# Transformer layer: gated convolution, differential attention, top-two routed expert feed-forward

A Trainium2 kernel in Tile, and a series of changes to it. Each change is traced through the code, then its result is given.

The kernel takes 512 tokens of width 1024 through an input projection, a gated causal convolution, differential attention, an output projection and a feed-forward over 32 experts. Projection weights stream through `ws` and are split into a high and a low fp32r part, so that `mm3` uses three matmuls per product; the generator `stream()` issues most of these while queued chains fill in the work of the vector, scalar and GpSimd engines. Experts run in 16 pairs, with 64 token slots per expert: `index` turns a one-hot matrix into row numbers, indirect DMAs fetch rows of `hrow` and gates of `crow`, and `combine` adds the results into `y` through a selection matmul. Expert weights pass through 16 ring slots of 8 KiB and one more in `moe`, and a runtime loop handles experts with more than 64 tokens. Semaphore waits are derived from the tiles that each instruction reads and writes, and a tile takes over a slot once the last access of the slot's former tile is done.

## The inputs

The reference program's inputs, by name, type and shape:

~~~text
x: float32 [1, 512, 1024]
attn_norm_g: float32 [1, 1024]
w_in: float32 [1, 1024, 3072]
conv_w: float32 [1, 3, 512]
conv_out_g: float32 [1, 512]
q_norm_g: float32 [1, 64]
k_norm_g: float32 [1, 64]
lambda_q1: float32 [1, 64]
lambda_k1: float32 [1, 64]
lambda_q2: float32 [1, 64]
lambda_k2: float32 [1, 64]
attn_subln_g: float32 [1, 128]
w_out: float32 [1, 1024, 1024]
ffn_norm_g: float32 [1, 1024]
w_router_group: float32 [1, 1024, 4]
w_router_expert: float32 [1, 1024, 32]
w_exp_gate: float32 [1, 4, 8, 1024, 512]
w_exp_up: float32 [1, 4, 8, 1024, 512]
w_exp_down: float32 [1, 4, 8, 512, 1024]
~~~

## The kernel

This version passes the check below.

~~~python
import math
from contextlib import ExitStack
import concourse.bass as bass
import concourse.tile as tile
from concourse import mybir
from concourse._compat import with_exitstack
F32 = mybir.dt.float32
F32R = mybir.dt.float32r
F16 = mybir.dt.float16
BF = mybir.dt.bfloat16
I32 = mybir.dt.int32
AF = mybir.ActivationFunctionType
OP = mybir.AluOpType
AX = mybir.AxisListType
P = 128
D = 1024
S = 512
NT = S // P
KD = D // P
NG = 4
NEG = 8
NE = NG * NEG
FE = 512
SLOTS = 64
NH = 4
HD = 64
EPS = 1e-6
LAM0 = 0.8 - 0.6 * math.exp(0.0)
RING = 16
MORE = 1
NONE = 2047
PAIRS = NE // 2
@with_exitstack
def layer(ctx: ExitStack, tc: tile.TileContext, x, attn_norm_g, w_in, conv_w, conv_out_g,
          q_norm_g, k_norm_g, lambda_q1, lambda_k1, lambda_q2, lambda_k2, attn_subln_g, w_out,
          ffn_norm_g, w_router_group, w_router_expert, w_exp_gate, w_exp_up, w_exp_down, out):
    nc = tc.nc
    V, A, T = nc.vector, nc.scalar, nc.tensor
    cons = ctx.enter_context(tc.tile_pool(name="cons", bufs=1))
    ring = ctx.enter_context(tc.tile_pool(name="ring", bufs=RING))
    ps_cm = tc.tile_pool(name="ps1", bufs=1, space=bass.MemoryType.PSUM)
    psum = ps_cm.__enter__()
    BANKS = {"A": 2, "K": 2, "S": 2, "T": 1, "O": 1}
    ctx.enter_context(tc.manual_schedule())
    def bank(tag, name, shape=(P, 512)):
        return psum.tile(list(shape), F32, name=name, tag=tag, bufs=BANKS[tag])
    def rtile(name, shape, dt=F32):
        return ring.tile(list(shape), dt, name=name, tag="w")
    def bc(ap, n):
        return ap.to_broadcast(n)
    c1_cm = tc.tile_pool(name="c1", bufs=1, reuse_waits="tile")
    c1 = c1_cm.__enter__()
    ws_cm = tc.tile_pool(name="ws", bufs=2, side="right", reuse_waits="tile")
    ws = ws_cm.__enter__()
    pt_cm = tc.tile_pool(name="pt", bufs=1, reuse_waits="tile")
    pt = pt_cm.__enter__()
    pq_cm = tc.tile_pool(name="pq", bufs=1, reuse_waits="tile")
    pq = pq_cm.__enter__()
    tiles = []
    for b in range(3):
        for kk in range(4):
            tiles.append((w_in, 2 * kk, 2, 1536 + 512 * b, 512))
    for e in range(4):
        for part in (0, 2, 1):
            tiles.append((w_in, 0, 8, 512 * part + P * e, P))
    JS = (0, 2, 1, 3)
    for jj in JS:
        tiles.append((w_out, 2 * jj, 2, 0, 512))
    for jj in range(4):
        tiles.append((w_out, 2 * jj, 2, 512, 512))
    N_IN, N_H1, N_END = 24, 28, 30
    raws, his, los = {}, {}, {}
    n_loaded = [0]
    def load_w(n):
        while n_loaded[0] <= min(n, len(tiles) - 1):
            i = n_loaded[0]
            n_loaded[0] += 1
            w, k0, nk, c0, ncol = tiles[i]
            raws[i] = ws.tile([P, nk, ncol], F32, name="raw", tag="raw", bufs=3)
            nc.sync.dma_start(raws[i], w[0].rearrange("(k p) f -> p k f", p=P)[:, k0:k0 + nk, c0:c0 + ncol])
    def split_w(i):
        if i < N_END:
            _, k0, nk, c0, ncol = tiles[i]
            his[i] = ws.tile([P, nk, ncol], F32R, name="whi", tag="whi")
            los[i] = ws.tile([P, nk, ncol], F32R, name="wlo", tag="wlo")
            A.activation(his[i], raws[i], AF.Copy)
            if i < 4:
                split_lo(i)
            else:
                add(chain(True), 0 if i < 12 else 2, split_lo, i, key=("lo", i))
    def split_lo(i):
        V.tensor_sub(los[i], raws.pop(i), his[i].bitcast(F32))
        load_w(i + 3)
    def split(hi, lo, raw):
        A.activation(hi, raw, AF.Copy)
        V.tensor_sub(lo, raw, hi.bitcast(F32))
    def mm3(o, lh, ll, rh, rl, start, stop):
        T.matmul(o, lh, rh, start=start, stop=False)
        T.matmul(o, lh, rl, start=False, stop=False)
        T.matmul(o, ll, rh, start=False, stop=stop)
    A.preload_act_table_set("natural_log_exp_and_others")
    y = cons.tile([P, NT, D], F32, name="y")
    xr = x[0].rearrange("(c p) d -> p c d", p=P)
    ga = pq.tile([8, P], F32, name="ga")
    nc.sync.dma_start(ga, attn_norm_g.rearrange("o (k p) -> (o k) p", p=P))
    for i in range(4):
        nc.sync.dma_start(y[:, :, 256 * i:256 * i + 256], xr[:, :, 256 * i:256 * i + 256])
        if i < 3:
            load_w(i)
    jp = pq.tile([P, P], I32, name="jp")
    nc.gpsimd.iota(jp, pattern=[[1, P]], base=0, channel_multiplier=-1)
    gst = pq.tile([27, P], F32, name="gst")
    G = nc.gpsimd
    G.dma_start(gst[0:4], conv_out_g.rearrange("o (k p) -> (o k) p", p=P))
    G.dma_start(gst[4:16], conv_w.rearrange("o w (k p) -> (o w k) p", p=P))
    G.dma_start(gst[16:17], attn_subln_g)
    for r, g in ((17, q_norm_g), (18, k_norm_g)):
        for h in range(2):
            G.dma_start(gst[r:r + 1, h * HD:(h + 1) * HD], g)
    G.dma_start(gst[19:27], ffn_norm_g.rearrange("o (k p) -> (o k) p", p=P))
    lt = ring.tile([P, 2, 2, HD], F32, name="lt", tag="w")
    for i, l in enumerate((lambda_q1, lambda_k1, lambda_q2, lambda_k2)):
        G.dma_start(lt[:, i // 2, i % 2, :], bass.AP(tensor=l.tensor, offset=l.offset, ap=[[0, P], [1, HD]]))
    wr = ring.tile([P, KD, NG + NE], F32, name="wr", tag="w")
    qk_raw = {b: rtile(f"qk{b}", [P, NT, 512]) for b in range(2)}
    G.dma_start(wr[:, :, 0:NG], w_router_group[0].rearrange("(k p) g -> p k g", p=P))
    G.dma_start(wr[:, :, NG:], w_router_expert[0].rearrange("(k p) g -> p k g", p=P))
    slots = cons.tile([P, SLOTS], F32, name="slots")
    G.iota(slots, pattern=[[1, SLOTS]], base=1, channel_multiplier=0,
           allow_small_or_imprecise_dtypes=True)
    tokcol = cons.tile([P, NT], F32, name="tokcol")
    G.iota(tokcol, pattern=[[P, NT]], base=-NONE, channel_multiplier=1, allow_small_or_imprecise_dtypes=True)
    tok16 = cons.tile([P, NT], F16, name="tok16")
    prio4 = cons.tile([P, NG], F32, name="prio4")
    G.iota(prio4, pattern=[[-1, NG]], base=NG, channel_multiplier=0, allow_small_or_imprecise_dtypes=True)
    prio32 = cons.tile([P, NE], F32, name="prio32")
    G.iota(prio32, pattern=[[-1, NE]], base=NE, channel_multiplier=0, allow_small_or_imprecise_dtypes=True)
    eidx = cons.tile([P, NE], F32, name="eidx")
    G.iota(eidx, pattern=[[1, NE]], base=0, channel_multiplier=0,
           allow_small_or_imprecise_dtypes=True)
    idf = cons.tile([P, P], F32, name="idf")
    V.tensor_scalar(idf, jp, 0.0, None, op0=OP.is_equal)
    eps = cons.tile([P, 1], F32, name="eps")
    V.memset(eps, EPS)
    def rsqrt(dst, src, scale, pool, n, via=None):
        v = pool.tile([P, n], F32, name="rv", bufs=2)
        z = pool.tile([P, n], F32, name="rz", bufs=2)
        V.tensor_scalar(v, src, scale, EPS, op0=OP.mult, op1=OP.add)
        A.activation(z, v, AF.Ln)
        A.activation(z, z, AF.Exp, scale=-0.5)
        V.scalar_tensor_tensor(v, v, -0.5, z, op0=OP.mult, op1=OP.mult)
        V.tensor_mul(v, v, z)
        V.scalar_tensor_tensor(dst, v, 1.5, z, op0=OP.add, op1=OP.mult)
    tick = [0]
    chains = []
    def chain(first=False):
        c = {"items": [], "last": tick[0]}
        chains.insert(0 if first else len(chains), c)
        return c
    def add(c, lag, f, *a, key=None):
        c["items"].append((lag, lambda: f(*a), key))
    def emit(c):
        c["items"].pop(0)[1]()
        c["last"] = tick[0]
    def drain(n):
        for c in list(chains):
            while n and c["items"] and tick[0] - c["last"] >= c["items"][0][0]:
                emit(c)
                n -= 1
            if not c["items"] and c.get("done"):
                chains.remove(c)
    def upto(key):
        for c in chains:
            while any(k == key for _, _, k in c["items"]):
                emit(c)
    def flush():
        for c in chains:
            while c["items"]:
                emit(c)
    def step(g, n=2):
        tick[0] += 1
        drain(n)
        return next(g, 0)
    def fill(n):
        for _ in range(n):
            if step(gen) == 0:
                return
    gT = cons.tile([P, 35], F32, name="gT")
    pg = bank("A", "pg")
    T.transpose(pg[:, 0:8], ga, idf[0:8, 0:8])
    V.tensor_copy(gT[:, 0:8], pg[:, 0:8])
    ssq = cons.tile([P, NT, 2], F32, name="ssq")
    rstd = cons.tile([P, NT], F32, name="rstd")
    xh = [rtile(f"xh{i}", [P, 4, S], F32R) for i in range(2)]
    xl = [rtile(f"xl{i}", [P, 4, S], F32R) for i in range(2)]
    def x_transposed(k):
        p = bank("SSTO"[k % 4], "pxt", (P, NT, P))
        for c in range(NT):
            T.transpose(p[:, c], y[:, c, k * P:(k + 1) * P], idf)
        p = p.rearrange("p a b -> p (a b)")
        h, l = xh[k // 4][:, k % 4], xl[k // 4][:, k % 4]
        A.activation(h, p, AF.Copy, scale=gT[:, k:k + 1])
        V.scalar_tensor_tensor(l, p, gT[:, k:k + 1], h.bitcast(F32), op0=OP.mult, op1=OP.subtract)
    x_transposed(0)
    split_w(0)
    x_transposed(1)
    maskb = pt.tile([P, P], BF, name="maskb")
    idb = pt.tile([P, P], BF, name="idb")
    onesf = pq.tile([P, P], F32, name="onesf")
    blk = pt.tile([P, P], F32, name="blk")
    tri = cons.tile([P, P], BF, name="tri")
    onesb = cons.tile([P, P], BF, name="onesb")
    wrg = c1.tile([P, KD, NG + NE], F32, name="wrg")
    g_sub = cons.tile([P, 1], F32, name="g_sub")
    g_q = cons.tile([P, 1], F32, name="g_q")
    nlam = cons.tile([P, 1], F32, name="nlam")
    le2 = cons.tile([P, 2], F32, name="le2")
    g_conv = gT[:, 8:12]
    g_cw = gT[:, 12:24]
    g_k = gT[:, 26:27]
    def consts_a():
        V.tensor_copy(tok16, tokcol)
        V.tensor_scalar(idb, jp, 0.0, None, op0=OP.is_equal)
        V.tensor_scalar(maskb, jp, 0.0, -3.0e38, op0=OP.is_gt, op1=OP.mult)
        V.tensor_scalar(tri, jp, 0.0, None, op0=OP.is_gt)
        G.memset(onesb, 1.0)
        G.memset(onesf, 1.0)
        G.memset(blk, 0.0)
        G.memset(blk[0:HD, 0:HD], 1.0)
        G.memset(blk[HD:P, HD:P], 1.0)
    def consts_b():
        p = bank("T", "pg2")
        T.transpose(p[:, 0:27], gst, idf[0:27, 0:27])
        V.tensor_copy(gT[:, 8:35], p[:, 0:27])
        V.tensor_scalar(g_sub, gT[:, 24:25], 1.0 - LAM0, None, op0=OP.mult)
        V.tensor_scalar(g_q, gT[:, 25:26], HD ** -0.5, None, op0=OP.mult)
    def consts_c():
        lp = lt[:, :, 0]
        V.tensor_mul(lp, lt[:, :, 0], lt[:, :, 1])
        V.tensor_reduce(le2, lp, axis=AX.X, op=OP.add)
        A.activation(le2, le2, AF.Exp)
        V.tensor_sub(nlam, le2[:, 1:2], le2[:, 0:1])
        V.tensor_scalar(nlam, nlam, LAM0, None, op0=OP.subtract)
        V.tensor_mul(wrg, wr, bc(gT[:, 27:35, None], [P, KD, NG + NE]))
    def x_squares(c):
        scr = pq.tile([P, D], F32, name="scr")
        A.activation(scr, y[:, c], AF.Square, accum_out=ssq[:, c, 0:1])
    rb = pt.tile([P, S], F32, name="rb")
    r2b = pt.tile([P, S], F32, name="r2b")
    vt = []
    dg = []
    stack = {}
    hs = pt.tile([P, 2, NT, 2 * NH], F32, name="hs")
    def rows_diag():
        dg.append(pq.tile([P, NT, P], F32, name="dg"))
        V.tensor_tensor(dg[0], bc(idf[:, None, :], [P, NT, P]), bc(rstd[:, :, None], [P, NT, P]), op=OP.mult)
    def rows_bcast(tag):
        p = bank(tag, "prb", (P, NT, P))
        for c in range(NT):
            T.matmul(p[:, c], onesf, dg[0][:, c], start=True, stop=True)
        p = p.rearrange("p a b -> p (a b)")
        A.activation(rb, p, AF.Copy)
        A.activation(r2b, p, AF.Square)
    def evac_qk(b, p, c):
        q = qk_raw[b][:, c]
        A.activation(q, p, AF.Copy, scale=rstd[:, c:c + 1])
    def squares_qk(b, c):
        sq = pq.tile([P, 512], F32, name="sq", bufs=2)
        A.activation(sq, qk_raw[b][:, c], AF.Square)
        V.tensor_reduce(hs[:, b, c], sq.rearrange("p (h d) -> p h d", d=HD), axis=AX.X, op=OP.add)
    def norm_qk(b):
        f = hs[:, b].rearrange("p c h -> p (c h)")
        rsqrt(f, f, 1.0 / HD, pt, NT * 2 * NH)
    dups = {}
    def dup_qk(b, m):
        d = dups[b, m] = pq.tile([P, NT, 2, HD], F32, name="dup", bufs=2)
        src = qk_raw[b][:, :, m * HD:(m + 1) * HD]
        r = hs[:, b, :, m]
        for s, eng in enumerate((G, V)):
            eng.tensor_tensor(d[:, :, s], src, bc(r[:, :, None], [P, NT, HD]), op=OP.mult)
    banks_t = {}
    def trans_qk(b, m, tag):
        p = banks_t[b, m] = bank(tag, "pst", (P, NT, P))
        d = dups.pop((b, m))
        for c in range(NT):
            T.transpose(p[:, c], d[:, c].rearrange("p a b -> p (a b)"), idf)
    def stack_qk(b, m):
        if (b, 'h') not in stack:
            stack[b, 'h'] = [rtile(f"st{b}h{i}", [P, 4, S], F32R) for i in range(2)]
            if b:
                stack[b, 'l'] = [rtile(f"st{b}l{i}", [P, 4, S], F32R) for i in range(2)]
        p = banks_t.pop((b, m)).rearrange("p a b -> p (a b)")
        h = stack[b, 'h'][m // 4][:, m % 4]
        A.activation(h, p, AF.Copy, scale=g_k if b else g_q)
        if b:
            V.scalar_tensor_tensor(stack[b, 'l'][m // 4][:, m % 4], p, g_k, h.bitcast(F32), op0=OP.mult,
                                   op1=OP.subtract)
        else:
            V.scalar_tensor_tensor(h[HD:P], p[HD:P], g_q[HD:P], h[HD:P].bitcast(F32), op0=OP.mult,
                                   op1=OP.subtract)
    def evac_v(p, c):
        if c == 0:
            vt.append(rtile("v", [P, NT, 512]))
        if c % 2:
            V.tensor_scalar(vt[0][:, c], p, rstd[:, c:c + 1], None, op0=OP.mult)
        else:
            A.activation(vt[0][:, c], p, AF.Copy, scale=rstd[:, c:c + 1])
    def queue_qk(b, banks, tag):
        c = chain()
        for t in range(NT):
            add(c, 0, evac_qk, b, banks[t], t)
        if b:
            add(c, 2, rows_bcast, tag)
        for t in range(NT):
            add(c, 0, squares_qk, b, t)
        add(c, 1, norm_qk, b)
        add(c, 3, dup_qk, b, 0)
        for m in range(2 * NH):
            if m + 1 < 2 * NH:
                add(c, 0, dup_qk, b, m + 1)
            add(c, (10, 6)[b] if m == 0 else 1 - b, trans_qk, b, m, tag)
            add(c, 1 - b, stack_qk, b, m, key=("st", b, m))
    mh, ml = [], []
    conv = {}
    def mixed(j):
        return mh[j // 4][:, j % 4], ml[j // 4][:, j % 4]
    def conv_xc(p, e):
        if not mh:
            mh.extend(rtile(f"mh{i}", [P, 4, S], F32R) for i in range(2))
            ml.extend(rtile(f"ml{i}", [P, 4, S], F32R) for i in range(2))
        conv[e, 'x'] = pc.tile([P, S], F32, name="xc")
        V.tensor_mul(conv[e, 'x'], p, r2b)
    def conv_c(p, e):
        u = conv[e, 'u'] = pc.tile([P, S + 2], F32, name="u")
        G.memset(u[:, 0:2], 0.0)
        V.tensor_mul(u[:, 2:], p, conv[e, 'x'])
    def conv_y(e, i):
        u = conv[e, 'u']
        if i == 0:
            conv[e] = pc.tile([P, S], F32, name="yc", bufs=2)
            V.tensor_scalar(conv[e], u[:, 0:S], g_cw[:, e:e + 1], None, op0=OP.mult)
        elif i < 3:
            V.scalar_tensor_tensor(conv[e], u[:, i:S + i], g_cw[:, 4 * i + e:4 * i + e + 1], conv[e],
                                   op0=OP.mult, op1=OP.add)
        else:
            G.tensor_tensor(conv[e], conv[e], rb, op=OP.mult)
    def conv_b(p, e):
        V.tensor_mul(conv[e], conv[e], p)
        conv[e, 's'] = pc.tile([P, S], F32, name="cs")
        A.activation(conv[e, 's'], conv[e], AF.Square)
    def conv_n(e):
        p = bank("T", "pcn")
        T.matmul(p, blk, conv[e, 's'], start=True, stop=True)
        V.tensor_scalar(conv[e, 's'], p, 1.0 / HD, EPS, op0=OP.mult, op1=OP.add)
        conv[e, 'z'] = pc.tile([P, S], F32, name="cz")
        A.activation(conv[e, 'z'], conv[e, 's'], AF.Ln)
        A.activation(conv[e, 'z'], conv[e, 'z'], AF.Exp, scale=-0.5)
    def conv_r(e, i):
        s, z = conv[e, 's'], conv[e, 'z']
        if i == 0:
            V.scalar_tensor_tensor(s, s, -0.5, z, op0=OP.mult, op1=OP.mult)
        elif i == 1:
            G.tensor_tensor(s, s, z, op=OP.mult)
        elif i == 2:
            V.scalar_tensor_tensor(s, s, 1.5, z, op0=OP.add, op1=OP.mult)
        else:
            V.scalar_tensor_tensor(conv[e], conv[e], g_conv[:, e:e + 1], s, op0=OP.mult, op1=OP.mult)
    def conv_o(e):
        h, l = mixed(e)
        A.activation(h, conv[e], AF.Copy)
        G.tensor_tensor(l, conv[e], h.bitcast(F32), op=OP.subtract)
    ob = []
    def four(b):
        tags = "AAKK" if b % 2 == 0 else "SSTO"
        return [bank(t, f"pq{b}") for t in tags]
    def stream():
        i = 0
        for b in range(3):
            banks = four(b)
            for kk in range(4):
                upto(("lo", i))
                split_w(i + 1)
                for k in range(2):
                    kg = 2 * kk + k
                    for c in range(NT):
                        ts = slice(c * P, (c + 1) * P)
                        mm3(banks[c], xh[kg // 4][:, kg % 4, ts], xl[kg // 4][:, kg % 4, ts],
                            his[i][:, k], los[i][:, k], kg == 0, kg == KD - 1)
                        if b == 2 and kg == KD - 1:
                            evac_v(banks[c], c)
                        yield 1
                    if b == 0 and kg < 6:
                        x_transposed(kg + 2)
                    if b == 0 and 2 <= kg < 6:
                        x_squares(kg - 2)
                    if b == 0 and kg == 5:
                        consts_a()
                        c = chain()
                        add(c, 0, consts_b)
                        add(c, 0, lambda: rsqrt(rstd, ssq[:, :, 0], 1.0 / D, pt, NT), key="rstd")
                        add(c, 0, rows_diag)
                        add(c, 0, consts_c)
                i += 1
            if b == 0:
                upto("rstd")
            if b < 2:
                queue_qk(b, banks, "KS"[b])
        for e in range(4):
            for part in (0, 2, 1):
                p = bank("A", "pcv")
                upto(("lo", i))
                split_w(i + 1)
                for k in range(KD):
                    mm3(p, his[i][:, k], los[i][:, k], xh[k // 4][:, k % 4], xl[k // 4][:, k % 4],
                        k == 0, k == KD - 1)
                    yield 1
                i += 1
                if part == 0:
                    c = chain()
                    add(c, 0, conv_xc, p, e)
                elif part == 2:
                    add(c, 0, conv_c, p, e)
                    for j in range(4):
                        add(c, 0, conv_y, e, j)
                else:
                    add(c, 0, conv_b, p, e)
                    add(c, 6, conv_n, e)
                    add(c, 3, conv_r, e, 0)
                    add(c, 0, conv_r, e, 1)
                    add(c, 3, conv_r, e, 2)
                    add(c, 0, conv_r, e, 3)
                    add(c, 0, conv_o, e, key=("cv", e))
        def out_tile(i, jj, o, first, last):
            for j in range(2):
                if jj < 2:
                    upto(("cv", 2 * jj + j))
                mhj, mlj = mixed(2 * jj + j)
                for c in range(NT):
                    ts = slice(c * P, (c + 1) * P)
                    mm3(o[c], mhj[:, ts], mlj[:, ts], his[i][:, j], los[i][:, j], first and j == 0, last and j == 1)
                    yield 1
        ob.append([bank(t, "po") for t in "KKAA"])
        for n, jj in enumerate(JS):
            upto(("lo", i))
            split_w(i + 1)
            yield from out_tile(i, jj, ob[0], n == 0, n == 3)
            i += 1
        for c in range(NT):
            h_add(c, 0, ob[0][c])
        ob.append([bank(t, "po1") for t in "SSTO"])
        for c in range(NT):
            add(rc, 2, h_transposed, c, 0)
            add(rc, 2, router, c, 0)
        c = chain()
        for j in range(2):
            add(c, 2, split_rest, j)
        for jj in range(2):
            upto(("lo", i))
            split_w(i + 1)
            yield from out_tile(i, jj, ob[1], jj == 0, False)
            i += 1
    gen = stream()
    fill(96)
    units = [(h, i) for h in range(NH) for i in range(NT)]
    att = {}
    ho = {}
    def scores(h, i):
        n = (i + 1) * P
        for b in range(2):
            for m in range(2):
                upto(("st", b, 2 * h + m))
        s = att[h, i] = [bank("S", f"ps{m}") for m in range(2)]
        for m in range(2):
            mm = 2 * (h % 2) + m
            q = stack[0, 'h'][h // 2][:, mm, i * P:(i + 1) * P]
            T.matmul(s[m][:, :n], q, stack[1, 'h'][h // 2][:, mm, :n], start=True, stop=False)
            T.matmul(s[m][:, :n], q, stack[1, 'l'][h // 2][:, mm, :n], start=False, stop=False)
            T.matmul(s[m][:, i * P:n], idb, maskb, start=False, stop=True)
    def softmax_a(h, i):
        n = (i + 1) * P
        s = att[h, i]
        nm = pc.tile([P, 2], F32, name="nm", bufs=2)
        l = pc.tile([P, 2], F32, name="l", bufs=2)
        pp = pc.tile([P, 2, S], F32, name="pp", bufs=2)
        for m in range(2):
            V.tensor_reduce(nm[:, m:m + 1], s[m][:, :n], axis=AX.X, op=OP.max, negate=True)
            A.activation(pp[:, m, :n], s[m][:, :n], AF.Exp, bias=nm[:, m:m + 1], accum_out=l[:, m:m + 1])
        att[h, i] = (pp, l)
    def softmax_b(h, i):
        n = (i + 1) * P
        pp, l = att[h, i]
        if i == 0:
            ho[h, 'c2'] = pc.tile([P, NT, 2], F32, name="hc", bufs=2)
            ho[h, 'c'] = ho[h, 'c2'][:, :, 0]
        rl = ho[h, 'c2'][:, i]
        V.reciprocal(rl, l)
        V.scalar_tensor_tensor(l[:, 1:2], l[:, 0:1], rl[:, 1:2], nlam, op0=OP.mult, op1=OP.mult)
        V.scalar_tensor_tensor(pp[:, 0, :n], pp[:, 1, :n], l[:, 1:2], pp[:, 0, :n], op0=OP.mult, op1=OP.add)
    def a_transposed(h, i):
        pp, _ = att[h, i]
        p = bank("T", "pat", (P, NT, P))
        for c in range(i + 1):
            T.transpose(p[:, c], pp[:, 0, c * P:(c + 1) * P], idf)
        aT = att[h, i] = pc.tile([P, NT, P], F32, name="aT")
        A.activation(aT[:, :i + 1], p[:, :i + 1], AF.Copy)
    def av(h, i):
        aT = att.pop((h, i))
        if i == 0:
            upto(("os", h - 1))
            ho[h] = bank("O", "pav", (P, NT, P))
            ho[h, 'r'] = pc.tile([P, NT], F32, name="ro", bufs=2)
        for c in range(i + 1):
            T.matmul(ho[h][:, i], aT[:, c], vt[0][:, c, h * P:(h + 1) * P], start=(c == 0), stop=(c == i))
    def o_squares(h, i):
        so = pc.tile([P, P], F32, name="so", bufs=2)
        A.activation(so, ho[h][:, i], AF.Square, scale=ho[h, 'c'][:, i:i + 1], accum_out=ho[h, 'r'][:, i:i + 1])
    def o_norm(h):
        rsqrt(ho[h, 'r'], ho[h, 'r'], 1.0 / P, pc, NT)
        V.tensor_mul(ho[h, 'r'], ho[h, 'r'], ho[h, 'c'])
    def o_scale(h):
        on = ho[h, 'n'] = pc.tile([P, NT, P], F32, name="on")
        V.tensor_mul(on, ho[h], bc(ho[h, 'r'][:, :, None], [P, NT, P]))
    def o_transposed(h):
        p = bank("T", "pot", (P, NT, P))
        for i in range(NT):
            T.transpose(p[:, i], ho[h, 'n'][:, i], idf)
        p = p.rearrange("p a b -> p (a b)")
        mhj, mlj = mixed(4 + h)
        A.activation(mhj, p, AF.Copy, scale=g_sub)
        V.scalar_tensor_tensor(mlj, p, g_sub, mhj.bitcast(F32), op0=OP.mult, op1=OP.subtract)
    oc = {}
    def after_av(h, i):
        if i == 0:
            oc[h] = chain()
        add(oc[h], 1, o_squares, h, i)
        if i == NT - 1:
            add(oc[h], 1, o_norm, h)
            add(oc[h], 3, o_scale, h, key=("os", h))
            add(oc[h], 2, o_transposed, h, key=("ot", h))
    upto(("st", 1, 1))
    upto(("st", 1, 7))
    pq_cm.__exit__(None, None, None)
    pc_cm = tc.tile_pool(name="pc", bufs=1, reuse_waits="tile")
    pc = pc_cm.__enter__()
    prev = None
    for u in units:
        scores(*u)
        if prev is not None:
            a_transposed(*prev)
        softmax_a(*u)
        fill(3)
        if prev is not None:
            av(*prev)
            after_av(*prev)
        softmax_b(*u)
        fill(3)
        prev = u
    a_transposed(*prev)
    fill(3)
    av(*prev)
    after_av(*prev)
    fill(18)
    flush()
    pc_cm.__exit__(None, None, None)
    pt_cm.__exit__(None, None, None)
    po_cm = tc.tile_pool(name="po", bufs=1, reuse_waits="tile")
    po = po_cm.__enter__()
    gfb = po.tile([P, D], F32, name="gfb")
    A.dma_start(gfb, bass.AP(tensor=ffn_norm_g.tensor, offset=ffn_norm_g.offset, ap=[[0, P], [1, D]]))
    w1h = po.tile([P, 4, 512], F32R, name="w1h")
    w1l = po.tile([P, 4, 512], F32R, name="w1l")
    def split_rest(j):
        load_w(N_END + j)
        split(w1h[:, 2 * j:2 * j + 2], w1l[:, 2 * j:2 * j + 2], raws.pop(N_END + j))
    def h_add(c, half, p):
        ys = y[:, c, half * 512:(half + 1) * 512]
        V.tensor_add(ys, ys, p)
        sq = po.tile([P, 512], F32, name="hsq")
        A.activation(sq, ys, AF.Square, accum_out=ssq[:, c, half:half + 1])
    hT = {}
    prs = []
    rc = chain()
    def h_transposed(c, hf):
        if not prs:
            prs.append(bank("A", "pr", (P, NT, NG + NE)))
        p = bank("K", "pht", (P, 4, P))
        for j in range(4):
            k = 4 * hf + j
            T.transpose(p[:, j], y[:, c, k * P:(k + 1) * P], idf)
        hT[c, hf] = po.tile([P, 4, P], F32, name="hT", bufs=2)
        A.activation(hT[c, hf], p, AF.Copy)
    def router(c, hf):
        for j in range(4):
            k = 4 * hf + j
            T.matmul(prs[0][:, c], hT[c, hf][:, j], wrg[:, k], start=(c == 0 and k == 0),
                     stop=(c == NT - 1 and k == KD - 1), skip_group_check=True)
    fill(1000)
    flush()
    ws_cm.__exit__(None, None, None)
    kp = ctx.enter_context(tc.tile_pool(name="kp", bufs=1, side="right", reuse_waits="tile"))
    comb = kp.tile([P, NT, NE], F32, name="comb")
    posm = kp.tile([P, NT, NE], F32, name="posm")
    cnt = kp.tile([P, NE], F32, name="cnt")
    rt_cm = tc.tile_pool(name="rt", bufs=1, side="right", reuse_waits="tile")
    rt = rt_cm.__enter__()
    pieces = []
    for q in range(PAIRS):
        pieces += [(2 * q, j) for j in range(4)]
        if q:
            pieces += [(2 * q - 2 + h, 4 + j) for j in range(2) for h in range(2)]
        pieces += [(2 * q + 1, j) for j in range(4)]
    pieces += [(NE - 2 + h, 4 + j) for j in range(2) for h in range(2)]
    loaded, consumed, slot = [0], [0], [0]
    wt = {}
    def w_src(e, j):
        mat = (w_exp_gate, w_exp_up)[j % 2] if j < 4 else w_exp_down
        src = mat[0].rearrange("g e a b -> (g e) a b")
        src = src[e] if isinstance(e, int) else src[bass.ds(e, 1)].rearrange("o a b -> (o a) b")
        if j < 4:
            return src.rearrange("(p k) f -> p k f", k=KD)[:, 4 * (j // 2):4 * (j // 2) + 4], (4, 512)
        src = src.rearrange("(p k) f -> p k f", k=4)
        return src[:, 2 * (j - 4):2 * (j - 4) + 2], (2, 1024)
    def load_piece(e, j):
        src, shape = w_src(e, j)
        i = slot[0] % (RING + MORE)
        slot[0] += 1
        t = rtile("we", [P, *shape]) if i < RING else moe.tile([P, *shape], F32, name="wm", tag=f"wm{i}")
        nc.sync.dma_start(t, src)
        return t
    def pump(limit):
        while loaded[0] < len(pieces) and loaded[0] - consumed[0] < limit:
            wt[pieces[loaded[0]]] = load_piece(*pieces[loaded[0]])
            loaded[0] += 1
    pump(RING - 4)
    dram = ctx.enter_context(tc.tile_pool(name="dram", bufs=1, space=bass.MemoryType.DRAM))
    hrow = dram.tile([S, D], F32, name="hrow")
    crow = dram.tile([S, NE], F32, name="crow")
    def rtt(name, *shape, dt=F32, bufs=1):
        return rt.tile([P] + list(shape), dt, name=name, bufs=bufs)
    def h_norm(c):
        n = rstd[:, c:c + 1]
        v = rtt("hv", 2, bufs=2)
        z = rtt("hz", 1, bufs=2)
        V.tensor_add(v[:, 0:1], ssq[:, c, 0:1], ssq[:, c, 1:2])
        yield
        V.tensor_scalar(v[:, 0:1], v[:, 0:1], 1.0 / D, EPS, op0=OP.mult, op1=OP.add)
        A.activation(z, v[:, 0:1], AF.Ln)
        A.activation(z, z, AF.Exp, scale=-0.5)
        yield
        V.scalar_tensor_tensor(v[:, 1:2], v[:, 0:1], -0.5, z, op0=OP.mult, op1=OP.mult)
        yield
        V.tensor_mul(v[:, 0:1], v[:, 1:2], z)
        yield
        V.scalar_tensor_tensor(n, v[:, 0:1], 1.5, z, op0=OP.add, op1=OP.mult)
        yield
        t = po.tile([P, KD, P], F32, name="ht")
        V.scalar_tensor_tensor(t, y[:, c].rearrange("p (q k) -> p k q", k=KD), n,
                               gfb.rearrange("p (q k) -> p k q", k=KD), op0=OP.mult, op1=OP.mult)
        A.dma_start(hrow[c * P:(c + 1) * P, :], t.rearrange("p k q -> p (k q)"))
        yield
    dg4 = rtt("dg4", NT, NG)
    m2 = rtt("m2", NT)
    oh1 = rtt("oh1", NT, NE)
    oh2 = rtt("oh2", NT, NE)
    ohm = rtt("ohm", NT, NE, dt=BF)
    rm = rtt("rm", NT, 6)
    def top1(w, v, mx, mp, prio):
        V.tensor_reduce(mx, v, axis=AX.X, op=OP.max)
        yield
        V.scalar_tensor_tensor(w, v, mx, prio, op0=OP.is_equal, op1=OP.mult)
        yield
        V.tensor_reduce(mp, w, axis=AX.X, op=OP.max)
        yield
    def route(c):
        m = [rm[:, c, i:i + 1] for i in range(6)]
        w4 = rtt("w4", NG, bufs=2)
        pen = rtt("pen", NG, bufs=2)
        w32 = rtt("w32", NE, bufs=2)
        d32 = rtt("d32", NE, bufs=2)
        lg = prs[0][:, c, 0:NG]
        yield from top1(w4, lg, m[0], m[1], prio4)
        V.tensor_scalar(pen, w4, m[1], 1.0, op0=OP.is_equal, op1=OP.subtract)
        yield
        V.scalar_tensor_tensor(d32.rearrange("p (g e) -> p g e", g=NG), bc(pen[:, :, None], [P, NG, NEG]), 3.0e38,
                               prs[0][:, c, NG:].rearrange("p (g e) -> p g e", g=NG), op0=OP.mult, op1=OP.add)
        yield
        yield from top1(w32, d32, m[2], m[3], prio32)
        V.tensor_scalar(oh1[:, c], w32, m[3], None, op0=OP.is_equal)
        yield
        V.scalar_tensor_tensor(d32, oh1[:, c], -3.0e38, d32, op0=OP.mult, op1=OP.add)
        yield
        yield from top1(w32, d32, m[4], m[5], prio32)
        V.scalar_tensor_tensor(ohm[:, c], w32, m[5], oh1[:, c], op0=OP.is_equal, op1=OP.add)
        yield
    pps = []
    def positions(c):
        if not pps:
            pps.append(bank("A", "ppos", (P, NT + 1, NE)))
        for cc in range(c + 1):
            T.matmul(pps[0][:, c], tri if cc == c else onesb, ohm[:, cc], start=(cc == 0), stop=(cc == c))
    def place(c):
        V.scalar_tensor_tensor(posm[:, c], pps[0][:, c], 1.0, ohm[:, c], op0=OP.add, op1=OP.mult)
    def tail(c):
        gn, gr = h_norm(c), route(c)
        for g in (gn, gr, gn, gr, gr, gr, gn, gr, gn, gr, gn, gr, gn, gr):
            next(g)
            yield
        for _ in gr:
            yield
    def advance(g, n):
        for _ in range(n):
            next(g, 0)
    tails = [tail(c) for c in range(NT)]
    def out_rest(c, js):
        ts = slice(c * P, (c + 1) * P)
        for j in js:
            mhj, mlj = mixed(j)
            mm3(ob[1][c], mhj[:, ts], mlj[:, ts], w1h[:, j - 4], w1l[:, j - 4], False, j == KD - 1)
    out_rest(0, (4,))
    for c in range(NT):
        out_rest(c, (5,))
        if c:
            router(c - 1, 1)
            advance(tails[c - 1], 9)
        out_rest(c, (6, 7))
        h_add(c, 1, ob[1][c])
        if c < NT - 1:
            out_rest(c + 1, (4,))
        h_transposed(c, 1)
        if c > 1:
            positions(c - 2)
            place(c - 2)
        if c:
            advance(tails[c - 1], 50)
    router(NT - 1, 1)
    positions(NT - 2)
    place(NT - 2)
    advance(tails[3], 50)
    positions(NT - 1)
    place(NT - 1)
    po_cm.__exit__(None, None, None)
    c1_cm.__exit__(None, None, None)
    moe = ctx.enter_context(tc.tile_pool(name="moe", bufs=1, reuse_waits="tile"))
    pump(RING + MORE)
    def gates():
        eg4 = rtt("eg4", NT, NG)
        V.tensor_sub(dg4, prs[0][:, :, 0:NG], bc(rm[:, :, 0, None], [P, NT, NG]))
        V.tensor_sub(m2, rm[:, :, 4], rm[:, :, 2])
        V.tensor_sub(oh2, ohm, oh1)
        V.tensor_mul(dg4, dg4, bc(rstd[:, :, None], [P, NT, NG]))
        V.tensor_mul(m2, m2, rstd)
        e2 = rtt("e2", NT)
        A.activation(eg4, dg4, AF.Exp)
        A.activation(e2, m2, AF.Exp)
        A.preload_act_table_set("silu_and_others")
        gate = rtt("gate", NT)
        V.tensor_reduce(gate, eg4, axis=AX.X, op=OP.add)
        V.reciprocal(gate, gate)
        w12 = rtt("w12", 2, NT)
        V.tensor_scalar(w12[:, 0], e2, 1.0, None, op0=OP.add)
        V.reciprocal(w12[:, 0], w12[:, 0])
        V.tensor_mul(w12[:, 0], w12[:, 0], gate)
        V.tensor_mul(w12[:, 1], w12[:, 0], e2)
        V.tensor_mul(oh1, oh1, bc(w12[:, 0, :, None], [P, NT, NE]))
        V.tensor_mul(oh2, oh2, bc(w12[:, 1, :, None], [P, NT, NE]))
        V.tensor_add(comb, oh1, oh2)
        A.dma_start(crow.rearrange("(c p) e -> p c e", p=P), comb)
    HS = (slice(0, SLOTS), slice(SLOTS, P))
    vcol = kp.tile([P, PAIRS], F32, name="vcol")
    tokrow = kp.tile([P, S], F32, name="tokrow")
    G.iota(tokrow, pattern=[[1, S]], base=-NONE, channel_multiplier=0, allow_small_or_imprecise_dtypes=True)
    rows, cws = {}, {}
    def one_hot(pos, n):
        oh = moe.tile([P, NT, n, SLOTS], F16, name="oh", tag="oh")
        V.tensor_tensor(oh, bc(slots[:, None, None, :], [P, NT, n, SLOTS]),
                        bc(pos[:, :, :, None], [P, NT, n, SLOTS]), op=OP.is_equal)
        return oh.rearrange("p c n s -> p c (n s)")
    def index(oh, v, tag):
        m = oh.shape[-1]
        p = bank(tag, "pi", (P, 2))
        for c in range(NT):
            T.matmul(p[0:m, 0:1], oh[:, c], tok16[:, c:c + 1], start=(c == 0), stop=(c == NT - 1))
        i = moe.tile([P, 1], I32, name="idx", tag="idx", bufs=4)
        V.tensor_scalar(i[0:m], p[0:m, 0:1], float(NONE), None, op0=OP.add)
        V.tensor_copy(v, p[0:m, 0:1])
        return i
    def fetch(i, m):
        x = moe.tile([P, KD, P], F32, name="xr", tag="xr", bufs=2)
        w = moe.tile([P, NE], F32, name="cw", tag="cw", bufs=4)
        fetch_rows(x, i, m)
        return x, w
    def fetch_rows(x, i, m):
        G.indirect_dma_start(out=x[0:m].rearrange("p k q -> p (k q)"), out_offset=None, in_=hrow[:, :],
                             in_offset=bass.IndirectOffsetOnAxis(ap=i[0:m, 0:1], axis=0),
                             bounds_check=S - 1, oob_is_err=False)
    def fetch_gates(w, i, m):
        G.indirect_dma_start(out=w[0:m], out_offset=None, in_=crow[:, :],
                             in_offset=bass.IndirectOffsetOnAxis(ap=i[0:m, 0:1], axis=0),
                             bounds_check=S - 1, oob_is_err=False)
    def prepare(qs, tag="A"):
        n = len(qs)
        oh = one_hot(posm[:, :, 2 * qs[0]:2 * qs[0] + 2 * n], 2 * n)
        def rest():
            ix = [index(oh[:, :, P * j:P * (j + 1)], vcol[:, q:q + 1], tag) for j, q in enumerate(qs)]
            for q, i in zip(qs, ix):
                rows[q], cws[q] = fetch(i, P)
            return lambda: [fetch_gates(cws[q], i, P) for q, i in zip(qs, ix)]
        return rest
    def turned(x, m, tag="A"):
        xt = moe.tile([P, KD, P], F32, name="xt", tag="xt", bufs=2)
        for k2 in range(2):
            p = bank(tag, "pxt2", (P, 4, P))
            for j in range(4):
                T.transpose(p[:, j, 0:m], x[0:m, 4 * k2 + j], idf[0:m, 0:m])
            if k2:
                V.tensor_copy(xt[:, 4 * k2:4 * k2 + 4, 0:m], p[:, :, 0:m])
            else:
                A.activation(xt[:, 4 * k2:4 * k2 + 4, 0:m], p[:, :, 0:m], AF.Copy)
        return xt
    def gate_up(w, x, h, p):
        for k in range(KD):
            l = x[:, k, HS[h]]
            T.matmul(p[HS[1 - h]], l, w[2 * (k // 4)][:, k % 4], start=(k == 0), stop=(k == KD - 1))
            T.matmul(p[HS[h]], l, w[2 * (k // 4) + 1][:, k % 4], start=(k == 0), stop=(k == KD - 1))
    def activate(act, p, h, w):
        t = moe.tile([P, FE], F32, name="sil", tag="sil")
        A.activation(t[HS[h]], p[HS[1 - h]], AF.Silu)
        V.scalar_tensor_tensor(act[HS[h]].rearrange("s (c q) -> s q c", c=4), t[HS[h]].rearrange("s (q c) -> s q c", c=4),
                               w, p[HS[h]].rearrange("s (q c) -> s q c", c=4), op0=OP.mult, op1=OP.mult)
    def down_t(act, m, tag="A"):
        p = bank(tag, "pat2", (P, 4, P))
        for c in range(4):
            T.transpose(p[:, c, 0:m], act[0:m, c * P:(c + 1) * P], idf[0:m, 0:m])
        aT = moe.tile([P, 4, P], F32, name="aT2", tag="aT2")
        A.activation(aT[:, :, 0:m], p[:, :, 0:m], AF.Copy)
        return aT
    def down(ws2, aT):
        p = [bank("D", "pdn") for _ in range(2)]
        for c in range(4):
            for hf in range(2):
                for h in range(len(ws2)):
                    T.matmul(p[hf][HS[h]], aT[:, c, HS[h]], ws2[h][c // 2][:, c % 2, hf * 512:(hf + 1) * 512],
                             start=(c == 0), stop=(c == 3))
        return p
    def down_split(p, m):
        rh = moe.tile([P, 2, 512], F32R, name="rh", tag="rh", bufs=2)
        rl = moe.tile([P, 2, 512], F32R, name="rl", tag="rl", bufs=2)
        for hf in range(2):
            A.activation(rh[0:m, hf], p[hf][0:m], AF.Copy)
            V.tensor_sub(rl[0:m, hf], p[hf][0:m], rh[0:m, hf].bitcast(F32))
        return rh, rl
    def select(v, m):
        s = moe.tile([P, S], F32R, name="sel", tag="sel", bufs=2)
        V.tensor_scalar(s[0:m], tokrow[0:m], v, None, op0=OP.is_equal)
        return s
    def combine(parts, m, c, hf):
        p = bank("C", "pcb")
        ts = slice(c * P, (c + 1) * P)
        last = len(parts) - 1
        for n, (s, rh, rl) in enumerate(parts):
            T.matmul(p, s[0:m, ts], rh[0:m, hf], start=(n == 0), stop=False)
            T.matmul(p, s[0:m, ts], rl[0:m, hf], start=False, stop=(n == last))
        ys = y[:, c, hf * 512:(hf + 1) * 512]
        V.tensor_add(ys, ys, p)
    def overflow_count():
        V.tensor_scalar(nt, cnt, float(SLOTS), None, op0=OP.is_gt)
        for j in range(2, S // SLOTS):
            V.scalar_tensor_tensor(nt, cnt, float(SLOTS * j), nt, op0=OP.is_gt, op1=OP.add)
        V.tensor_copy(inc[:, 0], nt)
        a = 0
        for sh in (1, 2, 4, 8, 16):
            V.tensor_copy(inc[:, 1 - a, 0:sh], inc[:, a, 0:sh])
            V.tensor_add(inc[:, 1 - a, sh:], inc[:, a, sh:], inc[:, a, :NE - sh])
            a = 1 - a
        V.tensor_copy(tot, inc[:, a, NE - 1:NE])
        V.memset(it, 0.0)
        return inc[:, a]
    def lt_(name, *shape, dt=F32):
        return lp.tile([P] + list(shape), dt, name=name)
    oc = out[0].rearrange("(c p) d -> p c d", p=P)
    def overflow(inc):
        n = nc.values_load(tot[0:1, 0:1], min_val=0, max_val=NE)
        with tc.For_i(0, n, 1):
            le = lt_("le", NE)
            ei = lt_("ei", 1)
            eb = lt_("eb", 1)
            V.tensor_scalar(le, inc, it, None, op0=OP.is_le)
            V.tensor_reduce(ei, le, axis=AX.X, op=OP.add)
            V.tensor_mul(le, le, nt)
            V.tensor_reduce(eb, le, axis=AX.X, op=OP.add)
            V.tensor_sub(eb, it, eb)
            V.tensor_scalar(eb, eb, 1.0, float(SLOTS), op0=OP.add, op1=OP.mult)
            V.tensor_scalar(it, it, 1.0, None, op0=OP.add)
            eint = lt_("eint", 1, dt=I32)
            V.tensor_copy(eint, ei)
            dyn = nc.sync.value_load(eint[0:1, 0:1], min_val=0, max_val=NE - 1)
            w = [load_piece(dyn, j) for j in range(6)]
            V.tensor_scalar(le, eidx, ei, None, op0=OP.is_equal)
            t32 = lt_("t32", NT, NE)
            pcol = lt_("pcol", NT)
            V.tensor_mul(t32, posm, bc(le[:, None, :], [P, NT, NE]))
            V.tensor_reduce(pcol, t32, axis=AX.X, op=OP.add)
            V.tensor_scalar(pcol, pcol, eb, None, op0=OP.subtract)
            v = lt_("v", 1)
            i = index(one_hot(pcol[:, :, None], 1), v[0:SLOTS], "A")
            x, cw = fetch(i, SLOTS)
            fetch_gates(cw, i, SLOTS)
            wcol = lt_("wcol", 1)
            V.tensor_mul(le[0:SLOTS], le[0:SLOTS], cw[0:SLOTS])
            V.tensor_reduce(wcol[0:SLOTS], le[0:SLOTS], axis=AX.X, op=OP.add)
            xt = turned(x, SLOTS)
            p = bank("G", "pgu")
            gate_up(w, xt, 0, p)
            act = moe.tile([P, FE], F32, name="act", tag="act", bufs=2)
            activate(act, p, 0, wcol[0:SLOTS])
            r = down_split(down([w[4:6]], down_t(act, SLOTS)), SLOTS)
            s = select(v[0:SLOTS], SLOTS)
            for c in range(NT):
                for hf in range(2):
                    combine([(s, *r)], SLOTS, c, hf)
            nc.sync.dma_start(oc, y)
    for _ in range(2):
        G.memset(moe.tile([P, KD, P], F32, name="xr", tag="xr", bufs=2), 0.0)
    for _ in range(4):
        G.memset(moe.tile([P, NE], F32, name="cw", tag="cw", bufs=4), 0.0)
    ready = prepare((0, 1), "S")()
    gates()
    xts = {0: turned(rows.pop(0), P, "K")}
    ready()
    for cc in range(NT):
        T.matmul(pps[0][:, NT], onesb, ohm[:, cc], start=(cc == 0), stop=(cc == NT - 1))
    V.tensor_copy(cnt, pps[0][:, NT])
    ps_cm.__exit__(None, None, None)
    psum = ctx.enter_context(tc.tile_pool(name="ps2", bufs=2, space=bass.MemoryType.PSUM, reuse_waits="tile"))
    BANKS = {"G": 2, "A": 2, "D": 2, "C": 2}
    rt_cm.__exit__(None, None, None)
    lp = ctx.enter_context(tc.tile_pool(name="lp", bufs=1, side="right", reuse_waits="tile"))
    nt = lp.tile([P, NE], F32, name="nt")
    inc = lp.tile([P, 2, NE], F32, name="inc")
    tot = lp.tile([P, 1], I32, name="tot")
    it = lp.tile([P, 1], F32, name="it")
    def used(n):
        consumed[0] += n
        pump(RING + MORE)
    acts, parts = {}, {}
    def expert(e):
        q, h = e // 2, e % 2
        if not h:
            acts[q] = moe.tile([P, FE], F32, name="act", tag="act", bufs=2)
        p = bank("G", "pgu")
        gate_up([wt.pop((e, j)) for j in range(4)], xts[q], h, p)
        used(4)
        activate(acts[q], p, h, cws[q][HS[h], e:e + 1])
    def down_pair(q, aT):
        p = down([[wt.pop((2 * q + h, 4 + j)) for j in range(2)] for h in range(2)], aT)
        used(4)
        parts[q] = (select(vcol[:, q:q + 1], P), *down_split(p, P))
    def combine_all(qs):
        for c in range(NT):
            for hf in range(2):
                combine([parts[q] for q in qs], P, c, hf)
        for q in qs:
            parts.pop(q)
    for q in range(PAIRS):
        expert(2 * q)
        if q:
            aT = down_t(acts.pop(q - 1), P)
        if q + 1 < PAIRS:
            xts[q + 1] = turned(rows.pop(q + 1), P)
        more = q % 2 == 0 and q + 2 < PAIRS
        if more:
            rest = prepare((q + 2, q + 3))
        if q:
            down_pair(q - 1, aT)
        expert(2 * q + 1)
        if q == 1:
            inc = overflow_count()
        if more:
            rest()()
        if q and q % 2 == 0:
            combine_all((q - 2, q - 1))
        elif q == PAIRS - 1:
            combine_all((q - 1,))
    q = PAIRS - 1
    down_pair(q, down_t(acts.pop(q), P))
    for c in range(NT):
        for hf in range(2):
            combine([parts[q]], P, c, hf)
            nc.sync.dma_start(oc[:, c, 512 * hf:512 * hf + 512], y[:, c, 512 * hf:512 * hf + 512])
    overflow(inc)
_INS = ['x', 'attn_norm_g', 'w_in', 'conv_w', 'conv_out_g', 'q_norm_g', 'k_norm_g', 'lambda_q1', 'lambda_k1',
        'lambda_q2', 'lambda_k2', 'attn_subln_g', 'w_out', 'ffn_norm_g', 'w_router_group', 'w_router_expert',
        'w_exp_gate', 'w_exp_up', 'w_exp_down']
_OUTS = [((1, 512, 1024), 'float32')]
def kernel(**inputs):
    import numpy as _np
    import concourse.bacc as _bacc
    import concourse.tile as _tile
    from concourse import mybir as _mybir
    from concourse.bass_utils import run_bass_kernel_spmd as _run
    nc = _bacc.Bacc("TRN2", target_bir_lowering=False, num_devices=1)
    arrays, args = {}, []
    for name in _INS:
        a = _np.ascontiguousarray(inputs[name])
        if a.dtype.kind in "iu":
            a = a.astype(_np.int64)
        arrays[f"in_{name}_dram"] = a
        args.append(nc.dram_tensor(f"in_{name}_dram", a.shape, _mybir.dt.from_np(a.dtype), kind="ExternalInput").ap())
    for i, (shape, dtype) in enumerate(_OUTS):
        dt = _mybir.dt.from_np(_np.dtype(dtype))
        args.append(nc.dram_tensor(f"out_{i}_dram", shape, dt, kind="ExternalOutput").ap())
    with _tile.TileContext(nc) as tc:
        layer(tc, *args)
    r = _run(nc, [arrays], core_ids=[0])
    got = tuple(r.results[0][f"out_{i}_dram"] for i in range(len(_OUTS)))
    return got[0]
~~~

## The check

Each version is built for the chip and then run in the instruction-level simulator with its race detector on. The run must end, and the outputs must be finite and agree with the reference within bounds. A version can fail by a data race (a PSUM bank conflict among them), a semaphore race, a deadlock, NaN or inf, wrong values, a read of memory that it has not written, or a refusal by the build. The simulator fills memory that was never written with NaN and refuses most reads of bytes that still belong to an earlier tile. Tile gives a tile its slot at its first write; tiles of one tag take their slots in the order in which the code first writes them, while other ready work may be reordered; a deadlock over slots is found when the kernel is built.

## Change 1, to the kernel above

~~~diff
--- before.py
+++ after.py
@@ -780,7 +780,7 @@
         p = bank(tag, "pi", (P, 2))
         for c in range(NT):
             T.matmul(p[0:m, 0:1], oh[:, c], tok16[:, c:c + 1], start=(c == 0), stop=(c == NT - 1))
-        i = moe.tile([P, 1], I32, name="idx", tag="idx", bufs=4)
+        i = moe.tile([P, 1], I32, name="idx", tag="idx", bufs=2)
         V.tensor_scalar(i[0:m], p[0:m, 0:1], float(NONE), None, op0=OP.add)
         V.tensor_copy(v, p[0:m, 0:1])
         return i
@@ -797,15 +797,10 @@
         G.indirect_dma_start(out=w[0:m], out_offset=None, in_=crow[:, :],
                              in_offset=bass.IndirectOffsetOnAxis(ap=i[0:m, 0:1], axis=0),
                              bounds_check=S - 1, oob_is_err=False)
-    def prepare(qs, tag="A"):
-        n = len(qs)
-        oh = one_hot(posm[:, :, 2 * qs[0]:2 * qs[0] + 2 * n], 2 * n)
-        def rest():
-            ix = [index(oh[:, :, P * j:P * (j + 1)], vcol[:, q:q + 1], tag) for j, q in enumerate(qs)]
-            for q, i in zip(qs, ix):
-                rows[q], cws[q] = fetch(i, P)
-            return lambda: [fetch_gates(cws[q], i, P) for q, i in zip(qs, ix)]
-        return rest
+    def prepare(q, tag="A"):
+        i = index(one_hot(posm[:, :, 2 * q:2 * q + 2], 2), vcol[:, q:q + 1], tag)
+        rows[q], cws[q] = fetch(i, P)
+        return i
     def turned(x, m, tag="A"):
         xt = moe.tile([P, KD, P], F32, name="xt", tag="xt", bufs=2)
         for k2 in range(2):
@@ -921,15 +916,17 @@
             nc.sync.dma_start(oc, y)
     for _ in range(2):
         G.memset(moe.tile([P, KD, P], F32, name="xr", tag="xr", bufs=2), 0.0)
-    for _ in range(4):
-        G.memset(moe.tile([P, NE], F32, name="cw", tag="cw", bufs=4), 0.0)
-    ready = prepare((0, 1), "S")()
-    gates()
-    xts = {0: turned(rows.pop(0), P, "K")}
-    ready()
+    for _ in range(3):
+        G.memset(moe.tile([P, NE], F32, name="cw", tag="cw", bufs=3), 0.0)
+    i0 = prepare(0, "S")
     for cc in range(NT):
         T.matmul(pps[0][:, NT], onesb, ohm[:, cc], start=(cc == 0), stop=(cc == NT - 1))
     V.tensor_copy(cnt, pps[0][:, NT])
+    xts = {0: turned(rows.pop(0), P, "K")}
+    gates()
+    fetch_gates(cws[0], i0, P)
+    i1 = prepare(1, "S")
+    fetch_gates(cws[1], i1, P)
     ps_cm.__exit__(None, None, None)
     psum = ctx.enter_context(tc.tile_pool(name="ps2", bufs=2, space=bass.MemoryType.PSUM, reuse_waits="tile"))
     BANKS = {"G": 2, "A": 2, "D": 2, "C": 2}
@@ -967,16 +964,14 @@
             aT = down_t(acts.pop(q - 1), P)
         if q + 1 < PAIRS:
             xts[q + 1] = turned(rows.pop(q + 1), P)
-        more = q % 2 == 0 and q + 2 < PAIRS
-        if more:
-            rest = prepare((q + 2, q + 3))
+        if q + 2 < PAIRS:
+            i = prepare(q + 2)
+            fetch_gates(cws[q + 2], i, P)
         if q:
             down_pair(q - 1, aT)
         expert(2 * q + 1)
         if q == 1:
             inc = overflow_count()
-        if more:
-            rest()()
         if q and q % 2 == 0:
             combine_all((q - 2, q - 1))
         elif q == PAIRS - 1:
~~~

The change prepares one pair at a time instead of two, sets `idx` to two buffers, memsets three `cw` tiles with `bufs=3`, and leaves `fetch` at `bufs=4`. Two things are to be checked: whether every `cw` slot that `fetch` hands out is fully written before `activate` reads it, and whether each `idx` tile keeps its slot until `fetch_rows` and `fetch_gates` have read it.

The loop `for _ in range(3):` declares three `cw` tiles in `moe` with `bufs=3`. The next call on that tag is `w = moe.tile([P, NE], F32, name="cw", tag="cw", bufs=4)` in `fetch`, first reached from `i0 = prepare(0, "S")`. Tiles of one tag in one pool share one set of slots, so the tag has a single count. `moe` holds 3 for `cw` when `fetch` asks for 4; the two declarations contradict each other, and the build refuses at this call.

A second risk lies behind it. Under four slots the fourth would never be zeroed, and `fetch_gates` skips rows whose index is 2047, above `S - 1` = 511, so in those rows `activate` would read whatever bytes the slot held before. That needs a run, while the tag is checked during the build.

`idx` is declared only in `index`, with `bufs=2`. `fetch_rows` reads it inside `prepare`, and the matching `fetch_gates` is written before the next `prepare`. A third index therefore takes a slot whose two readers precede it, so this place holds. The refusal comes from `cw` alone.

Verdict: the build refuses it.

Result: the version was refused by the build.

~~~text
AssertionError: In a pool, same tags must have the same bufs, align_bytes and offset, but bufs 4 != 3 or align_bytes 32 != 32 or offset None != None for cw
  line 1008, in kernel: layer(tc, *args)
  line 921, in layer: i0 = prepare(0, "S")
  line 802, in prepare: rows[q], cws[q] = fetch(i, P)
  line 789, in fetch: w = moe.tile([P, NE], F32, name="cw", tag="cw", bufs=4)
~~~

## Change 2, to the kernel above

~~~diff
--- before.py
+++ after.py
@@ -780,13 +780,13 @@
         p = bank(tag, "pi", (P, 2))
         for c in range(NT):
             T.matmul(p[0:m, 0:1], oh[:, c], tok16[:, c:c + 1], start=(c == 0), stop=(c == NT - 1))
-        i = moe.tile([P, 1], I32, name="idx", tag="idx", bufs=4)
+        i = moe.tile([P, 1], I32, name="idx", tag="idx", bufs=2)
         V.tensor_scalar(i[0:m], p[0:m, 0:1], float(NONE), None, op0=OP.add)
         V.tensor_copy(v, p[0:m, 0:1])
         return i
     def fetch(i, m):
         x = moe.tile([P, KD, P], F32, name="xr", tag="xr", bufs=2)
-        w = moe.tile([P, NE], F32, name="cw", tag="cw", bufs=4)
+        w = moe.tile([P, NE], F32, name="cw", tag="cw", bufs=3)
         fetch_rows(x, i, m)
         return x, w
     def fetch_rows(x, i, m):
@@ -797,15 +797,10 @@
         G.indirect_dma_start(out=w[0:m], out_offset=None, in_=crow[:, :],
                              in_offset=bass.IndirectOffsetOnAxis(ap=i[0:m, 0:1], axis=0),
                              bounds_check=S - 1, oob_is_err=False)
-    def prepare(qs, tag="A"):
-        n = len(qs)
-        oh = one_hot(posm[:, :, 2 * qs[0]:2 * qs[0] + 2 * n], 2 * n)
-        def rest():
-            ix = [index(oh[:, :, P * j:P * (j + 1)], vcol[:, q:q + 1], tag) for j, q in enumerate(qs)]
-            for q, i in zip(qs, ix):
-                rows[q], cws[q] = fetch(i, P)
-            return lambda: [fetch_gates(cws[q], i, P) for q, i in zip(qs, ix)]
-        return rest
+    def prepare(q, tag="A"):
+        i = index(one_hot(posm[:, :, 2 * q:2 * q + 2], 2), vcol[:, q:q + 1], tag)
+        rows[q], cws[q] = fetch(i, P)
+        return i
     def turned(x, m, tag="A"):
         xt = moe.tile([P, KD, P], F32, name="xt", tag="xt", bufs=2)
         for k2 in range(2):
@@ -921,15 +916,17 @@
             nc.sync.dma_start(oc, y)
     for _ in range(2):
         G.memset(moe.tile([P, KD, P], F32, name="xr", tag="xr", bufs=2), 0.0)
-    for _ in range(4):
-        G.memset(moe.tile([P, NE], F32, name="cw", tag="cw", bufs=4), 0.0)
-    ready = prepare((0, 1), "S")()
-    gates()
-    xts = {0: turned(rows.pop(0), P, "K")}
-    ready()
+    for _ in range(3):
+        G.memset(moe.tile([P, NE], F32, name="cw", tag="cw", bufs=3), 0.0)
+    i0 = prepare(0, "S")
     for cc in range(NT):
         T.matmul(pps[0][:, NT], onesb, ohm[:, cc], start=(cc == 0), stop=(cc == NT - 1))
     V.tensor_copy(cnt, pps[0][:, NT])
+    xts = {0: turned(rows.pop(0), P, "K")}
+    gates()
+    fetch_gates(cws[0], i0, P)
+    i1 = prepare(1, "S")
+    fetch_gates(cws[1], i1, P)
     ps_cm.__exit__(None, None, None)
     psum = ctx.enter_context(tc.tile_pool(name="ps2", bufs=2, space=bass.MemoryType.PSUM, reuse_waits="tile"))
     BANKS = {"G": 2, "A": 2, "D": 2, "C": 2}
@@ -967,16 +964,14 @@
             aT = down_t(acts.pop(q - 1), P)
         if q + 1 < PAIRS:
             xts[q + 1] = turned(rows.pop(q + 1), P)
-        more = q % 2 == 0 and q + 2 < PAIRS
-        if more:
-            rest = prepare((q + 2, q + 3))
+        if q + 2 < PAIRS:
+            i = prepare(q + 2)
+            fetch_gates(cws[q + 2], i, P)
         if q:
             down_pair(q - 1, aT)
         expert(2 * q + 1)
         if q == 1:
             inc = overflow_count()
-        if more:
-            rest()()
         if q and q % 2 == 0:
             combine_all((q - 2, q - 1))
         elif q == PAIRS - 1:
~~~

The change prepares one pair at a time instead of two, with `idx` at two buffers and `cw` at three in both the memsets and `fetch`. Two things are to be checked: whether three `cw` slots cover all `cws` entries live when `prepare(q + 2)` runs before `expert(2 * q + 1)`, and whether each `fetch_gates` reads `crow` only after `gates` has written it.

In turn `q`, `expert(2 * q + 1)` has yet to read `cws[q]`, `cws[q + 1]` waits for the next turn, and `prepare(q + 2)` with its `fetch_gates` adds a third tile. Tag `cw` has `bufs=3` in both calls. `cws[q + 2]` takes the slot of `cws[q - 1]`, whose last reader `expert(2 * q - 1)` ended the turn before; at `q` = 0 it takes the third memset tile's slot. The memsets fill all 128 x 32 elements of each slot, so rows skipped for index 2047 hold finite values. With two `idx` slots, pair `q`'s two readers stand before `prepare(q + 2)`.

`gates` ends in `A.dma_start(crow.rearrange("(c p) e -> p c e", p=P), comb)`, and `fetch_gates(cws[0], i0, P)` and all later ones follow `gates()`. They name `crow[:, :]`, so each waits for that write's completion, the order that "DMA: Bandwidth & Descriptors" in the Trainium skill requires. `prepare(0, "S")`, before `gates`, fetches only from `hrow`.

Both "S" banks are free: `h_add(c, 1, ob[1][c])` read their former tiles earlier.

Verdict: it passes the check.

Result: the version passed the check.

## Change 3, on top of change 2

~~~diff
--- before.py
+++ after.py
@@ -118,7 +118,9 @@
         for h in range(2):
             G.dma_start(gst[r:r + 1, h * HD:(h + 1) * HD], g)
     G.dma_start(gst[19:27], ffn_norm_g.rearrange("o (k p) -> (o k) p", p=P))
-    lt = ring.tile([P, 2, 2, HD], F32, name="lt", tag="w")
+    early = ring.tile([P, 4 * HD + D], F32, name="early", tag="w")
+    lt = early[:, 0:4 * HD].rearrange("p (a b d) -> p a b d", a=2, b=2)
+    gfb = early[:, 4 * HD:]
     for i, l in enumerate((lambda_q1, lambda_k1, lambda_q2, lambda_k2)):
         G.dma_start(lt[:, i // 2, i % 2, :], bass.AP(tensor=l.tensor, offset=l.offset, ap=[[0, P], [1, HD]]))
     wr = ring.tile([P, KD, NG + NE], F32, name="wr", tag="w")
@@ -128,6 +130,8 @@
     slots = cons.tile([P, SLOTS], F32, name="slots")
     G.iota(slots, pattern=[[1, SLOTS]], base=1, channel_multiplier=0,
            allow_small_or_imprecise_dtypes=True)
+    tokrow = cons.tile([P, S], F32, name="tokrow")
+    G.iota(tokrow, pattern=[[1, S]], base=-NONE, channel_multiplier=0, allow_small_or_imprecise_dtypes=True)
     tokcol = cons.tile([P, NT], F32, name="tokcol")
     G.iota(tokcol, pattern=[[P, NT]], base=-NONE, channel_multiplier=1, allow_small_or_imprecise_dtypes=True)
     tok16 = cons.tile([P, NT], F16, name="tok16")
@@ -211,6 +215,7 @@
     tri = cons.tile([P, P], BF, name="tri")
     onesb = cons.tile([P, P], BF, name="onesb")
     wrg = c1.tile([P, KD, NG + NE], F32, name="wrg")
+    gfp = c1.tile([P, KD, P], F32, name="gfp")
     g_sub = cons.tile([P, 1], F32, name="g_sub")
     g_q = cons.tile([P, 1], F32, name="g_q")
     nlam = cons.tile([P, 1], F32, name="nlam")
@@ -219,6 +224,7 @@
     g_cw = gT[:, 12:24]
     g_k = gT[:, 26:27]
     def consts_a():
+        nc.sync.dma_start(gfb, bass.AP(tensor=ffn_norm_g.tensor, offset=ffn_norm_g.offset, ap=[[0, P], [1, D]]))
         V.tensor_copy(tok16, tokcol)
         V.tensor_scalar(idb, jp, 0.0, None, op0=OP.is_equal)
         V.tensor_scalar(maskb, jp, 0.0, -3.0e38, op0=OP.is_gt, op1=OP.mult)
@@ -242,6 +248,7 @@
         V.tensor_sub(nlam, le2[:, 1:2], le2[:, 0:1])
         V.tensor_scalar(nlam, nlam, LAM0, None, op0=OP.subtract)
         V.tensor_mul(wrg, wr, bc(gT[:, 27:35, None], [P, KD, NG + NE]))
+        G.tensor_copy(gfp, gfb.rearrange("p (q k) -> p k q", k=KD))
     def x_squares(c):
         scr = pq.tile([P, D], F32, name="scr")
         A.activation(scr, y[:, c], AF.Square, accum_out=ssq[:, c, 0:1])
@@ -565,8 +572,6 @@
     pt_cm.__exit__(None, None, None)
     po_cm = tc.tile_pool(name="po", bufs=1, reuse_waits="tile")
     po = po_cm.__enter__()
-    gfb = po.tile([P, D], F32, name="gfb")
-    A.dma_start(gfb, bass.AP(tensor=ffn_norm_g.tensor, offset=ffn_norm_g.offset, ap=[[0, P], [1, D]]))
     w1h = po.tile([P, 4, 512], F32R, name="w1h")
     w1l = po.tile([P, 4, 512], F32R, name="w1l")
     def split_rest(j):
@@ -653,9 +658,8 @@
         yield
         V.scalar_tensor_tensor(n, v[:, 0:1], 1.5, z, op0=OP.add, op1=OP.mult)
         yield
-        t = po.tile([P, KD, P], F32, name="ht")
-        V.scalar_tensor_tensor(t, y[:, c].rearrange("p (q k) -> p k q", k=KD), n,
-                               gfb.rearrange("p (q k) -> p k q", k=KD), op0=OP.mult, op1=OP.mult)
+        t = po.tile([P, KD, P], F32, name="ht", bufs=2)
+        V.scalar_tensor_tensor(t, y[:, c].rearrange("p (q k) -> p k q", k=KD), n, gfp, op0=OP.mult, op1=OP.mult)
         A.dma_start(hrow[c * P:(c + 1) * P, :], t.rearrange("p k q -> p (k q)"))
         yield
     dg4 = rtt("dg4", NT, NG)
@@ -767,8 +771,6 @@
         A.dma_start(crow.rearrange("(c p) e -> p c e", p=P), comb)
     HS = (slice(0, SLOTS), slice(SLOTS, P))
     vcol = kp.tile([P, PAIRS], F32, name="vcol")
-    tokrow = kp.tile([P, S], F32, name="tokrow")
-    G.iota(tokrow, pattern=[[1, S]], base=-NONE, channel_multiplier=0, allow_small_or_imprecise_dtypes=True)
     rows, cws = {}, {}
     def one_hot(pos, n):
         oh = moe.tile([P, NT, n, SLOTS], F16, name="oh", tag="oh")
@@ -918,14 +920,14 @@
         G.memset(moe.tile([P, KD, P], F32, name="xr", tag="xr", bufs=2), 0.0)
     for _ in range(3):
         G.memset(moe.tile([P, NE], F32, name="cw", tag="cw", bufs=3), 0.0)
-    i0 = prepare(0, "S")
+    i0 = prepare(0)
     for cc in range(NT):
         T.matmul(pps[0][:, NT], onesb, ohm[:, cc], start=(cc == 0), stop=(cc == NT - 1))
     V.tensor_copy(cnt, pps[0][:, NT])
     xts = {0: turned(rows.pop(0), P, "K")}
     gates()
     fetch_gates(cws[0], i0, P)
-    i1 = prepare(1, "S")
+    i1 = prepare(1)
     fetch_gates(cws[1], i1, P)
     ps_cm.__exit__(None, None, None)
     psum = ctx.enter_context(tc.tile_pool(name="ps2", bufs=2, space=bass.MemoryType.PSUM, reuse_waits="tile"))
~~~

The change loads `gfb` early into a ring tile, permutes it into `gfp`, moves `tokrow` to `cons`, doubles `ht`, and lets both opening `prepare` calls use bank tag "A". Two things are to be checked: whether tag "A" has a bank free for `prepare(0)` while `prs` and `pps` still have later accesses, and whether `early` keeps its slot until `gfp` is copied.

Tag "A" has two banks in the first PSUM pool, held by `pr` and `ppos`. After `i0 = prepare(0)` come the matmuls into `pps[0][:, NT]` and the read of `prs` in `gates`. The `pi` tile of `prepare(0)` would wait for a bank that neither tile gives up before those later instructions, which is a circle if the order of the code is kept.

`early` is filled by the lambda loads and by `nc.sync.dma_start(gfb, ...)` in `consts_a`; its last reader, `G.tensor_copy(gfp, ...)`, is in `consts_c`. It keeps its slot until then, and its 5120 bytes fit the 8192-byte slot.

SBUF is met first, at `pc`. `tokrow` adds 2 KiB to `cons`, making 19.97, and `gfp` adds 4 KiB to `c1`, making 5.13. With `ring` 128, `ws` 28 and `pt` 5.75, 186.84 KiB are taken. The page "SBUF — State Buffer" of the Trainium skill gives about 208 usable, so some 21 remain. `pc` needs 26016 bytes, 25.41 KiB, of which `pp` alone takes 8. The build refuses the pool.

Verdict: the build refuses it.

Result: the version was refused by the build.

~~~text
ValueError: Not enough space for pool "pc" with 25.40625 kb per partition, max_allocated=0 in MemoryType.SB. There was 21 kb per partition left
  Pool allocated at kernel.py:551
  line 1010, in kernel: layer(tc, *args)
~~~

## Change 4, on top of change 2

~~~diff
--- before.py
+++ after.py
@@ -925,7 +925,7 @@
     xts = {0: turned(rows.pop(0), P, "K")}
     gates()
     fetch_gates(cws[0], i0, P)
-    i1 = prepare(1, "S")
+    i1 = prepare(1)
     fetch_gates(cws[1], i1, P)
     ps_cm.__exit__(None, None, None)
     psum = ctx.enter_context(tc.tile_pool(name="ps2", bufs=2, space=bass.MemoryType.PSUM, reuse_waits="tile"))
~~~

The change moves the PSUM tile of `prepare(1)` from bank tag "S" to the default tag "A" while the first PSUM pool is still open. Two things are to be checked: whether the "A" bank that this `pi` tile takes has had all its accesses issued earlier, `gates` reading `prs` included, and whether the last reads of `pps` complete independently of that tile.

Tag "A" of the first PSUM pool has two banks, and `pr` and `ppos` hold them when the expert phase begins. The `pi` tile of `i1 = prepare(1)` is the next "A" tile written. Ahead of that line stands `gates()`, whose `V.tensor_sub(dg4, prs[0][:, :, 0:NG], ...)` is the last access of `pr`. It needs `prs[0]` and `rm`, both complete from the routing loop, and nothing from pair 1. So `pr` gives its bank back without waiting for `pi`.

The last accesses of `ppos` are the four matmuls into `pps[0][:, NT]` and `V.tensor_copy(cnt, pps[0][:, NT])`. They stand before `xts = {0: turned(rows.pop(0), P, "K")}` and read only `onesb`, `ohm` and `ppos` itself, so this bank too is returned independently of `pi`.

The circle cannot close: both holders finish on instructions written earlier. `prepare(0, "S")`, which comes ahead of these accesses, draws on the two "S" banks, whose `ob[1]` tiles `h_add` has read. In its bank `pi` writes column 0 with `start=(c == 0)`, and only that column is read.

Verdict: it passes the check.

Result: the version passed the check.
